# A change to a kernel

A Trainium2 kernel in Tile. Each change is traced through the code before it is run; then its result is given, and at the end why.

## The inputs

From the reference program:

~~~python
D_MODEL = 1024
BATCH = 1
SEQ = 1024
DEPTH = 1
DEC_BATCH = 1
DEC_SEQ = 64
PAST_LEN = 512
CHUNK = 64
D_MIX = D_MODEL
D_A = 3 * D_MIX // 8
D_B = D_MIX // 4
D_C = D_MIX - D_A - D_B
HGRN_HEAD = 64
HGRN_HEADS = D_A // HGRN_HEAD
HGRN_BLOCK = 16
S5_GROUP = 16
S5_GROUPS = D_B // S5_GROUP
S5_STATE = 64
LRU_BLOCK = 64
LRU_HEADS = D_C // LRU_BLOCK
CONV_W = 4
LRU_C = 8.0
D_FF = -(-8 * D_MODEL // (3 * 256)) * 256
D_IN = 4 * D_A + D_B + 2 * D_C
EPS = 1e-6
kernel_name = "hymba_hgrn2_s5_rglru_stream_step"
F32 = jnp.float32
_first_inputs = setup_inputs
_narrow_inputs = setup_inputs
~~~

The reference program's inputs, by name, type and shape:

~~~text
x_prompt: float32 [1, 1024, 1024]
x_sample: float32 [1, 64, 1024]
state_hgrn: float32 [1, 1, 6, 64, 64]
state_s5_re: float32 [1, 1, 16, 64]
state_s5_im: float32 [1, 1, 16, 64]
state_rglru: float32 [1, 1, 384]
cache_conv: float32 [1, 1, 3, 384]
norm_mix: float32 [1, 1024]
w_in: float32 [1, 1024, 2560]
hgrn_lb: float32 [1, 384]
hgrn_norm: float32 [1, 384]
s5_lam_re: float32 [1, 16, 64]
s5_lam_im: float32 [1, 16, 64]
s5_log_dt: float32 [1, 16]
s5_b_re: float32 [1, 16, 64, 16]
s5_b_im: float32 [1, 16, 64, 16]
s5_c_re: float32 [1, 16, 16, 64]
s5_c_im: float32 [1, 16, 16, 64]
s5_d: float32 [1, 256]
s5_w_glu: float32 [1, 256, 256]
s5_b_glu: float32 [1, 256]
s5_norm: float32 [1, 256]
lru_conv_w: float32 [1, 4, 384]
lru_conv_b: float32 [1, 384]
lru_wa: float32 [1, 6, 64, 64]
lru_ba: float32 [1, 384]
lru_wx: float32 [1, 6, 64, 64]
lru_bx: float32 [1, 384]
lru_lam: float32 [1, 384]
lru_norm: float32 [1, 384]
w_out: float32 [1, 1024, 1024]
norm_ffn: float32 [1, 1024]
w_ffn_gate: float32 [1, 1024, 2816]
w_ffn_up: float32 [1, 1024, 2816]
w_ffn_down: float32 [1, 2816, 1024]
norm_final: float32 [1024]
~~~

## The kernel

This version passes the check below. Parts that the changes do not touch are left out, as marked.

~~~python
import math
from contextlib import ExitStack
import concourse.bass as bass
import concourse.tile as tile
from concourse import mybir
from concourse._compat import with_exitstack
from concourse.masks import make_identity
F32 = mybir.dt.float32
F32R = mybir.dt.float32r
BF16 = mybir.dt.bfloat16
I32 = mybir.dt.int32
AF = mybir.ActivationFunctionType
OP = mybir.AluOpType
PSUM = bass.MemoryType.PSUM
D = 1024
NK = 8
SEQ = 1024
DEC = 64
DA, DB, DC = 384, 256, 384
DIN = 2560
DFF = 2816
EPS = 1e-6
TMAX = 384
NCOL = 137
NSLOT = 138
SAMP = 129
GELU_S = math.sqrt(2.0 / math.pi)
RSQRT_SEED = float(0x5F3759DF)
TINY = 1e-30
WPRIO = 400
E_MAX = 1e19
GELU_C = 0.044715
GROUPS = [
# ... lines 34 to 38 left out
def trunk(ctx: ExitStack, tc: tile.TileContext, I: dict, O: list):
    nc = tc.nc
    V, A, G, PE = nc.vector, nc.scalar, nc.gpsimd, nc.tensor
    tt = V.tensor_tensor
    ts = V.tensor_scalar
    stt = V.scalar_tensor_tensor
    (y_p, y_s, hg_p, sr_p, si_p, lru_p, cv_p, hg_s, sr_s, si_s, lru_s, cv_s) = O
    def mm(out, lhsT, rhs, start=True, stop=True, **kw):
        PE.matmul(out, lhsT, rhs, start=start, stop=stop, **kw)
    const = ctx.enter_context(tc.tile_pool(name="const", bufs=1))
    wp = ctx.enter_context(tc.tile_pool(name="wp", bufs=3))
    xin = ctx.enter_context(tc.tile_pool(name="xin", bufs=3))
    dram = ctx.enter_context(tc.tile_pool(name="dram", bufs=2, space=bass.MemoryType.DRAM))
    big = ctx.enter_context(tc.tile_pool(name="big", bufs=6))
    ident = const.tile([128, 128], F32, name="ident")
    make_identity(nc, ident)
    eps = const.tile([128, 1], F32, name="eps")
    V.memset(eps, EPS)
    ones_d = const.tile([128, 128], F32, name="ones_d")
    V.memset(ones_d, 1.0 / D)
    tiny = const.tile([128, 1], F32, name="tiny")
    V.memset(tiny, TINY)
    cols = const.tile([128, 128], F32, name="cols")
    COL = {}
    small = const.tile([128, 16], F32, name="small")
    def col(name, i, n=1):
        c = COL[name] + i
        return cols[:, c:c + n]
    def x_src(grp):
        for s0, n, kind in grp["segs"]:
            for o in range(0, n, 128):
                w = min(128, n - o)
                src = I["x_prompt"][0] if kind == "p" else I["x_sample"][0]
                r0 = grp["tok"] + s0 + o if kind == "p" else o
                yield s0 + o, w, src[r0:r0 + w, :]
    def y_dst(grp):
        for s0, n, kind in grp["segs"]:
            for o in range(0, n, 128):
                w = min(128, n - o)
                dst = y_p[0] if kind == "p" else y_s[0]
                r0 = grp["tok"] + s0 + o if kind == "p" else o
                yield s0 + o, w, dst[r0:r0 + w, :]
    def weights(src, r0, nk, c0):
        with tc.high_priority(offset=WPRIO):
            return weights_(src, r0, nk, c0)
    def weights_(src, r0, nk, c0):
        parts = []
        for h0 in range(0, nk, 4):
            n = min(4, nk - h0)
            raw = wp.tile([128, 4, 128], F32, tag="raw", name="raw", bufs=4)
            hi = wp.tile([128, 4, 128], F32R, tag="whi", name="whi", bufs=4)
            lo = wp.tile([128, 4, 128], F32R, tag="wlo", name="wlo", bufs=4)
# ... lines 91 to 98 left out
    def dense(out, parts, acts):
        n = len(parts)
        for k in range(n):
            wh, wl = parts[k]
            ah, al = acts(k)
            mm(out, wh, ah, start=(k == 0), stop=False)
            mm(out, wh, al, start=False, stop=False)
            mm(out, wl, ah, start=False, stop=(k == n - 1))
    chain = [None]
    NOSYNC = mybir.DependencyInfo(mybir.DependencyClass.NoSync, mybir.DependencyReason.DATA)
    def act(out, in_, func, **kw):
        ins = A.activation(out, in_, func, **kw).ins
        if chain[0] is not None:
            tc.add_manual_dep(ins, chain[0].name, NOSYNC, reason="table order")
        chain[0] = ins
    def newton_rsqrt(y, x, t):
        ts(y.bitcast(I32), x.bitcast(I32), -0.5, RSQRT_SEED, op0=OP.mult, op1=OP.add)
        for _ in range(3):
            tt(t, y, y, op=OP.mult)
            stt(t, t, -0.5, x, op0=OP.mult, op1=OP.mult)
            stt(y, t, 1.5, y, op0=OP.add, op1=OP.mult)
    x1, x2, mhl, sums = {}, {}, {}, {}
    def bigtile(name, dt=F32R):
        return big.tile([128, NK, TMAX], dt, tag="big", name=name)
    def mixsplit(gi, tiles):
        T = GROUPS[gi]["T"]
        mh, ml = mhl[gi] = tiles
        for k in range(NK):
            A.copy(mh[:, k, :T], mix[gi][:, k, :T])
            tt(ml[:, k, :T], mix[gi][:, k, :T], mh[:, k, :T].bitcast(F32), op=OP.subtract)
    def outproj(gi, pool, xpool, xtag, pst, psd):
        grp = GROUPS[gi]
        T = grp["T"]
        mh, ml = mhl[gi]
        xs = []
        for off, n, src in x_src(grp):
            x = xin.tile([128, D], F32, tag="x", name="x")
            nc.sync.dma_start(x[:n], src)
            xs.append((off, n, x))
        sacc = pool.tile([128, TMAX], F32, tag="sacc", name="sacc")
        sums[gi] = (sacc, pst, xpool, xtag)
        for dm in range(NK):
            parts = weights(I["w_out"][0], 0, NK, 128 * dm)
            pt = pst()
            for off, n, x in xs:
                PE.transpose(pt[:, off:off + n], x[:n, dm * 128:(dm + 1) * 128], ident[:n, :n])
            xT = xpool.tile([128, TMAX], F32, tag=xtag, name="xT", bufs=2)
            A.copy(xT[:, :T], pt[:, :T])
            o = psd()
            dense(o[:, :T], parts, lambda k: (mh[:, k, :T], ml[:, k, :T]))
            xo = x1[gi][:, dm, :T]
            tt(xo, o[:, :T], xT[:, :T], op=OP.add)
            if dm == 0:
                A.activation(sacc[:, :T], xo, AF.Square)
            else:
                A.activation(xT[:, :T], xo, AF.Square)
                tt(sacc[:, :T], sacc[:, :T], xT[:, :T], op=OP.add)
            yield
    def norm2(gi):
        T = GROUPS[gi]["T"]
        sacc, pst, pool, tag = sums[gi]
        pn = pst()
        mm(pn[:, :T], ones_d, sacc[:, :T])
        ms = pool.tile([128, TMAX], F32, tag=tag, name="ms", bufs=2)
        ts(ms[:, :T], pn[:, :T], EPS, None, op0=OP.add)
        nt = pool.tile([128, TMAX], F32, tag=tag, name="nt", bufs=2)
        newton_rsqrt(sacc[:, :T], ms[:, :T], nt[:, :T])
    def x2prep(gi, pool, tiles):
        T = GROUPS[gi]["T"]
        sacc = sums[gi][0]
        xh, xl = x2[gi] = tiles
        for k in range(NK):
            t_ = pool.tile([128, TMAX], F32, tag="xT", name="xT", bufs=2)
            stt(t_[:, :T], x1[gi][:, k, :T], col("nf", k), sacc[:, :T], op0=OP.mult, op1=OP.mult)
            A.copy(xh[:, k, :T], t_[:, :T])
            tt(xl[:, k, :T], t_[:, :T], xh[:, k, :T].bitcast(F32), op=OP.subtract)
    with ExitStack() as ph1:
        p1 = ph1.enter_context(tc.tile_pool(name="p1", bufs=1))
        ps = ph1.enter_context(tc.tile_pool(name="ps", bufs=1, space=PSUM))
        def ps_mm():
            return ps.tile([128, 512], F32, tag="mm", name="mm", bufs=3)
        def ps_mx():
            return ps.tile([128, 512], F32, tag="mx", name="mx", bufs=2)
        def ps_A():
            return ps.tile([128, 2, 512], F32, tag="pA", name="pA", bufs=1)
        rows = p1.tile([128, 128], F32, tag="rows", name="rows")
        nrow = 8
        ldt = p1.tile([8, 2], F32, tag="ldt", name="ldt")
        nc.scalar.dma_start(ldt, I["s5_log_dt"].rearrange("a (j q) -> (a j) q", q=2))
        V.tensor_copy(rows[0:8, :].rearrange("r (q p) -> r q p", q=2),
                      ldt[:, :, None].to_broadcast([8, 2, 64]))
        COL["dt"] = 0
        flat = [
            ("nm", I["norm_mix"].rearrange("a (r c) -> (a r) c", c=128), 8),
            ("lb", I["hgrn_lb"].rearrange("a (r c) -> (a r) c", c=128), 3),
            ("hn", I["hgrn_norm"].rearrange("a (r c) -> (a r) c", c=128), 3),
            ("s5d", I["s5_d"].rearrange("a (r c) -> (a r) c", c=128), 2),
            ("s5b", I["s5_b_glu"].rearrange("a (r c) -> (a r) c", c=128), 2),
            ("s5n", I["s5_norm"].rearrange("a (r c) -> (a r) c", c=128), 2),
            ("cw", I["lru_conv_w"].rearrange("a j (r c) -> (a j r) c", c=128), 12),
            ("cb", I["lru_conv_b"].rearrange("a (r c) -> (a r) c", c=128), 3),
            ("ba", I["lru_ba"].rearrange("a (r c) -> (a r) c", c=128), 3),
            ("bx", I["lru_bx"].rearrange("a (r c) -> (a r) c", c=128), 3),
# ... lines 202 to 204 left out
            ("h0", I["state_rglru"].rearrange("a b (r c) -> (a b r) c", c=128), 3),
            ("cc", I["cache_conv"].rearrange("a b j (r c) -> (a b j r) c", c=128), 9),
            ("lre", I["s5_lam_re"].rearrange("a (j q) p -> (a j) (q p)", q=2), 8),
            ("lim", I["s5_lam_im"].rearrange("a (j q) p -> (a j) (q p)", q=2), 8),
            ("sr", I["state_s5_re"].rearrange("a b (j q) p -> (a b j) (q p)", q=2), 8),
            ("si", I["state_s5_im"].rearrange("a b (j q) p -> (a b j) (q p)", q=2), 8),
        ]
        for i, (name, ap, n) in enumerate(flat):
            COL[name] = nrow
            nc.scalar.dma_start(rows[nrow:nrow + n, :], ap)
            nrow += n
        pr = ps_mm()
        PE.transpose(pr[:, :nrow], rows[:nrow, :], ident[:nrow, :nrow])
        V.tensor_copy(cols[:, :nrow], pr[:, :nrow])
        us = big.tile([128, 2, 8, NCOL], F32, tag="big", name="us")
        G.memset(us[:, :, :, 128:129], 0.0)
        mix = {}
        xn = {}
        def phase0(gi):
            grp = GROUPS[gi]
            T = grp["T"]
            hi = big.tile([128, NK, TMAX], F32R, tag="big", name=f"xh{gi}")
            lo = big.tile([128, NK, TMAX], F32R, tag="big", name=f"xl{gi}")
            xn[gi] = (hi, lo)
            xs = []
            sq = xin.tile([128, 12], F32, tag="ss", name="ss", bufs=2)
            V.memset(sq, 1.0)
            for i, (off, n, src) in enumerate(x_src(grp)):
                x = xin.tile([128, D], F32, tag="x", name="x")
                nc.sync.dma_start(x[:n], src)
                A.activation(hi[:n].rearrange("p k t -> p (k t)")[:, :D], x[:n], AF.Square,
                             accum_out=sq[:n, i:i + 1])
                xs.append((off, n, x))
                yield
            ts(sq[:, 0:3], sq[:, 0:3], 1.0 / D, EPS, op0=OP.mult, op1=OP.add)
            newton_rsqrt(sq[:, 3:6], sq[:, 0:3], sq[:, 6:9])
            for i, (off, n, x) in enumerate(xs):
                ts(x[:n], x[:n], sq[:n, 3 + i:4 + i], None, op0=OP.mult)
            for k in range(NK):
                pt = ps_mm()
                for off, n, x in xs:
                    PE.transpose(pt[:, off:off + n], x[:n, k * 128:(k + 1) * 128], ident[:n, :n])
                A.activation(hi[:, k, :T], pt[:, :T], AF.Copy, scale=col("nm", k))
                stt(lo[:, k, :T], pt[:, :T], col("nm", k), hi[:, k, :T].bitcast(F32),
                    op0=OP.mult, op1=OP.subtract)
                yield
        def proj(gi, c0):
            T = GROUPS[gi]["T"]
            hi, lo = xn[gi]
            parts = weights(I["w_in"][0], 0, NK, c0)
            o = ps_mm()
            dense(o[:, :T], parts, lambda k: (hi[:, k, :T], lo[:, k, :T]))
            return o[:, :T]
        def uproj(gi):
            grp = GROUPS[gi]
            for m in range(2):
                o = proj(gi, 1536 + 128 * m)
                for s0, n, kind in grp["segs"]:
                    c0 = grp["cb"] if kind == "p" else SAMP
                    V.tensor_copy(us[:, m, :, c0:c0 + n // 8],
                                  o[:, s0:s0 + n].rearrange("p (c t) -> p t c", t=8))
                yield
        def inproj(gi, push):
            grp = GROUPS[gi]
            T = grp["T"]
            def tile_(name, w=TMAX):
                return p1.tile([128, w], F32, tag=name, name=name, bufs=2)
            for p in range(3):
                o = proj(gi, 1792 + 128 * p)
                xr = tile_("xr", TMAX + 6)
                off = 0
                for s0, n, kind in grp["segs"]:
                    if kind == "p":
                        V.tensor_copy(xr[:, off:off + 3], tail[:, p, :])
                    else:
                        c = COL["cc"]
                        V.tensor_copy(xr[:, off:off + 3], cols[:, c + p:c + p + 7:3])
                    A.copy(xr[:, off + 3:off + 3 + n], o[:, s0:s0 + n])
                    if kind == "p":
                        V.tensor_copy(tail[:, p, :], xr[:, off + n:off + n + 3])
                        if gi == 2:
                            V.tensor_copy(fin[:, 19 + p:19 + p + 7:3], xr[:, off + n:off + n + 3])
                    else:
                        V.tensor_copy(fin[:, 47 + p:47 + p + 7:3], xr[:, off + n:off + n + 3])
                    off += n + 3
                yield
                o = proj(gi, 2176 + 128 * p)
                gr, t1 = tile_("gr"), p1.tile([128, 3 * NCOL], F32, tag="sgt", name="gt")
                A.activation(t1[:, :T], o, AF.Square)
                ts(t1[:, :T], t1[:, :T], GELU_C, 1.0, op0=OP.mult, op1=OP.add)
                tt(t1[:, :T], o, t1[:, :T], op=OP.mult)
                act(t1[:, :T], t1[:, :T], AF.Tanh, scale=GELU_S)
                stt(gr[:, :T], t1[:, :T], 1.0, o, op0=OP.add, op1=OP.mult)
                yield
                o = proj(gi, 384 + 128 * p)
                e = tile_("f")
                act(e[:, :T], o, AF.Exp, scale=-1.0)
                yield
                o = proj(gi, 128 * p)
                q = tile_("q")
                A.copy(q[:, :T], o)
                yield
                o = proj(gi, 768 + 128 * p)
                v = tile_("v")
                A.copy(v[:, :T], o)
                yield
                o = proj(gi, 1152 + 128 * p)
                g = tile_("g")
                act(g[:, :T], o, AF.Tanh, scale=0.5)
                stt(g[:, :T], g[:, :T], 1.0, o, op0=OP.add, op1=OP.mult)
                push(unit(gi, p, e, q, v, g, xr, gr))
                yield
        pending = []
        def flush_ln():
            todo = pending[:]
            pending.clear()
            for ap, _ in todo:
                act(ap, ap, AF.Ln, bias=eps, scale=1.0)
            return todo
        def flush_exp(todo):
            for ap, done in todo:
                act(ap, ap, AF.Exp, scale=-0.5)
                done()
        def unit(gi, p, f, q, v, g, xr, gr):
            grp = GROUPS[gi]
            T = grp["T"]
            nch = T // 64
            def tmp(name):
                return p1.tile([128, TMAX], F32, tag=name, name=name, bufs=1)
            def v3(t_, n):
                return t_[:, :T].rearrange("p (b i) -> p b i", i=n)
            xc, la, r, t1 = tmp("xc"), tmp("la"), tmp("lr"), xr
            off = 0
            for s0, n, kind in grp["segs"]:
                o = xc[:, s0:s0 + n]
                ts(o, xr[:, off:off + n], col("cw", p), col("cb", p), op0=OP.mult, op1=OP.add)
                for j in range(1, 4):
                    stt(o, xr[:, off + j:off + j + n], col("cw", 3 * j + p), o,
# ... lines 343 to 396 left out
                def lru_done():
                    for j in range(3):
                        o = mix[gi][:, 5 + j, :T]
                        stt(o, o, hc[:, 9 + j:10 + j], lsq[:, :T], op0=OP.mult, op1=OP.mult)
# ... lines 401 to 412 left out
            yield
            def odd(t_):
                return t_[:, :T].rearrange("p (b z i) -> p b z i", z=2, i=16)[:, :, 1, :]
            def even(t_):
                return t_[:, :T].rearrange("p (b z i) -> p b z i", z=2, i=16)[:, :, 0, :]
            def half(t_, n=TMAX // 2):
                return t_[:, :T // 2].rearrange("p (b i) -> p b i", i=16)
            def second(t_):
                return t_[:, :T].rearrange("p (c z i) -> p c z i", z=2, i=32)[:, :, 1, :]
            def first(t_):
                return t_[:, :T].rearrange("p (c z i) -> p c z i", z=2, i=32)[:, :, 0, :]
            def half32(t_):
                return t_[:, :T // 2].rearrange("p (c i) -> p c i", i=32)
            q32, q64, k64 = (p1.tile([128, TMAX // 2], F32, tag=n, name=n) for n in ("q32", "q64", "k64"))
            eh = p1.tile([128, TMAX // 2], F32, tag="eh", name="eh", bufs=2)
            act(half(eh), odd(G16), AF.Exp)
            tt(half(q32), odd(q), half(eh), op=OP.mult)
            eh = p1.tile([128, TMAX // 2], F32, tag="eh", name="eh", bufs=2)
# ... lines 431 to 435 left out
            eh = p1.tile([128, TMAX // 2], F32, tag="eh", name="eh", bufs=2)
            act(half32(eh), second(G32), AF.Exp)
            tt(half32(q64), second(q), half32(eh), op=OP.mult)
            eh = p1.tile([128, TMAX // 2], F32, tag="eh", name="eh", bufs=2)
# ... lines 440 to 455 left out
            vt = p1.tile([128, 3, 128], F32, tag="vt", name="vt")
            kt = p1.tile([128, 3, 128], F32, tag="kt", name="kt")
# ... lines 458 to 498 left out
            po = ps.tile([128, 512], F32, tag="po", name="po", bufs=1)
# ... lines 500 to 505 left out
            S = St[p]
            for c in range(nch):
# ... lines 508 to 520 left out
                if not seg_s:
                    S["cur"] = 1 - S["cur"]
                if gi == 2 and c >= nch - 2:
                    dst = hg_s if seg_s else hg_p
                    for h in range(2):
                        hs = slice(64 * h, 64 * h + 64)
                        nc.gpsimd.dma_start(dst[0, 0, 2 * p + h], nxt[hs, hs])
                yield
            sq = p1.tile([128, TMAX], F32, tag="sqn", name="sqn", bufs=2)
            A.activation(sq[:, :T], po[:, :T], AF.Square)
            om = mix[gi][:, p, :T]
            stt(om, po[:, :T], hc[:, p:p + 1], g[:, :T], op0=OP.mult, op1=OP.mult)
            pn = ps_mx()
            mm(pn[:, :T], ones_h, sq[:, :T])
            A.copy(sq[:, :T], pn[:, :T])
            pending.append((sq[:, :T], lambda: tt(om, om, sq[:, :T], op=OP.mult)))
            yield
        ck = p1.tile([128, 30, 8], F32, tag="ck", name="ck")
        PW = p1.tile([128, 2, 9, 8], F32, tag="PW", name="PW")
        def cmul(o_r, o_i, a_r, a_i, b_r, b_i, t1, t2, eng=None):
            f = (eng or V).tensor_tensor
            f(t1, a_r, b_r, op=OP.mult)
            f(t2, a_i, b_i, op=OP.mult)
            f(o_r, t1, t2, op=OP.subtract)
            f(t1, a_r, b_i, op=OP.mult)
            f(t2, a_i, b_r, op=OP.mult)
            f(o_i, t1, t2, op=OP.add)
        S5 = {}
        def s5_params():
# ... lines 550 to 569 left out
            t3 = p1.tile([128, 3, 8], F32, tag="ct3", name="ct3")
            ti = p1.tile([128, 8], I32, tag="cti", name="cti")
# ... lines 572 to 629 left out
            ta, tb = ck[:, 26:30, :], p1.tile([128, 4, 8], F32, tag="ctb", name="ctb")
# ... lines 631 to 637 left out
        def t2k(name, shape, **kw):
            return p1.tile(shape, F32, tag=name, name=name, **kw)
        def s5_setup(qd):
            js = slice(2 * qd, 2 * qd + 2)
            gs = slice(4 * qd, 4 * qd + 4)
            def gsl(ap):
                return ap[0].rearrange("(j q) p n -> q p j n", q=2)
            br, bi = t2k("sbr", [128, 2, 16]), t2k("sbi", [128, 2, 16])
# ... lines 646 to 664 left out
            t2 = t2k("st2", [128, 2, 9, 16])
            def bc(ap):
                return ap[:, js, None].to_broadcast([128, 2, 16])
            cmul(bbr, bbi, bc(S5["gr"]), bc(S5["gi"]), br, bi, t1[:, :, 0, :], t2[:, :, 0, :])
            yield
            car, cai = t2k("scar", [128, 2, 9, 16]), t2k("scai", [128, 2, 9, 16])
            def pw(i):
                return PW[:, i, :, js].rearrange("p k j -> p j k")[:, :, :, None].to_broadcast([128, 2, 9, 16])
            def cb(ap):
                return ap[:, :, None, :].to_broadcast([128, 2, 9, 16])
            for j in range(2):
# ... lines 676 to 684 left out
            MV = t2k("sMV", [128, 2, 2, 128])
# ... lines 686 to 715 left out
            MT = t2k("sMT", [128, 4, 128])
# ... lines 717 to 752 left out
        def s5_run(qd):
# ... lines 754 to 757 left out
            ud = dram.tile([4, 8, 16, NCOL], F32, tag="ud", name="ud")
# ... lines 759 to 762 left out
            X = [t2k(f"sX{i}", [128, 2, NSLOT]) for i in range(2)]
# ... lines 764 to 780 left out
            H = []
# ... lines 782 to 814 left out
            yd = dram.tile([4, 8, 16, NCOL], F32, tag="yd", name="yd")
# ... lines 816 to 819 left out
        def s5_post():
            for ci, (a, b) in enumerate(((0, 3), (3, 6), (6, 8))):
# ... lines 822 to 844 left out
                sq = p1.tile([128, 4 * NCOL], F32, tag=("sU2", "sysb", "sMV")[ci], name="sq")
# ... lines 846 to 850 left out
                mm(pn[:, :w], ones_b, sq[:, :w])
                A.copy(sq[:, :w], pn[:, :w])
                def done(a=a, b=b, w=w, z=z, sq=sq):
                    sv = sq[:, :w].rearrange("p (t c) -> p t c", c=NCOL)
                    for gi in range(3):
                        grp = GROUPS[gi]
                        for m in range(2):
                            for s0, n, kind in grp["segs"]:
                                c0 = grp["cb"] if kind == "p" else SAMP
                                cs = slice(c0, c0 + n // 8)
                                stt(mix[gi][:, 3 + m, s0:s0 + n].rearrange("p (c t) -> p t c", t=8)[:, a:b, :],
                                    z[m][:, :, cs], hc[:, 14 + m:15 + m], sv[:, :, cs],
                                    op0=OP.mult, op1=OP.mult)
                pending.append((sq[:, :w], done))
                yield
        def run(g):
            for _ in g:
                pass
        class Side:
            def __init__(self, rate):
                self.q, self.rate, self.acc = [], rate, 0.0
            def push(self, g):
                self.q.append(g)
            def advance(self):
                while self.q:
                    try:
                        next(self.q[0])
                        return True
                    except StopIteration:
                        self.q.pop(0)
                return False
            def step(self):
                self.acc += self.rate
                while self.acc >= 1.0:
                    self.acc -= 1.0
                    if not self.advance():
                        self.acc = 0.0
                        return
        mixers, s5s = Side(3.5), Side(2.3)
        def drive(main):
            for _ in main:
                mixers.step()
                s5s.step()
        run(phase0(2))
        run(uproj(2))
        lbv, oml, spn = small[:, 0:3], small[:, 3:6], small[:, 6:9]
        e0, e1, e2 = small[:, 9:12], small[:, 12:15], p1.tile([128, 3], F32, tag="e2", name="e2")
        tt(e0, col("lb", 0, 3), col("lb", 0, 3), op=OP.subtract)
        act(e0, e0, AF.Exp)
        V.reciprocal(e1, e0)
        tt(e0, e0, e1, op=OP.mult)
        tt(lbv, e0, e0, op=OP.subtract)
        ts(oml, lbv, -1.0, 1.0, op0=OP.mult, op1=OP.add)
        ts(e0, col("lam", 0, 3), -1.0, None, op0=OP.mult)
        tt(e1, col("lam", 0, 3), e0, op=OP.min)
        act(e1, e1, AF.Exp)
        ts(e2, e1, 2.0, None, op0=OP.add)
        V.reciprocal(e2, e2)
        tt(e1, e1, e2, op=OP.mult)
        tt(e2, e1, e1, op=OP.mult)
        acc = p1.tile([128, 3], F32, tag="e3", name="e3")
# ... lines 912 to 915 left out
        tt(acc, acc, e1, op=OP.mult)
        ts(e0, e0, 0.0, None, op0=OP.max)
        stt(spn, acc, 2.0, e0, op0=OP.mult, op1=OP.add)
        sp4 = p1.tile([128, 6], F32, tag="sp8", name="sp4")
        ts(sp4[:, 0:3], spn, 4.0, None, op0=OP.mult)
        ts(sp4[:, 3:6], spn, -4.0, None, op0=OP.mult)
        hc = p1.tile([128, 16], F32, tag="hc", name="hc")
# ... lines 923 to 928 left out
        ones_h = p1.tile([128, 128], F32, tag="ones_h", name="ones_h")
# ... lines 930 to 932 left out
        ones_b = p1.tile([128, 128], F32, tag="ones_b", name="ones_b")
        V.memset(ones_b, 1.0 / (16 * DB))
        ones_c = p1.tile([128, 128], F32, tag="ones_c", name="ones_c")
        V.memset(ones_c, 1.0 / (4 * DC))
        smask = {}
        for n in (16, 32, 64):
            smask[n] = p1.tile([128, TMAX], BF16, tag=f"sm{n}", name=f"sm{n}")
            G.memset(smask[n], 1.0)
            G.memset(smask[n].rearrange("p (b i) -> p b i", i=n)[:, :, 0:1], 0.0)
        cidx = p1.tile([128, 64], I32, tag="qm", name="cidx")
        ridx = p1.tile([128, 64], I32, tag="km", name="ridx")
        m16 = p1.tile([128, 64], I32, tag="m16", name="m16")
        m32 = p1.tile([128, 32], I32, tag="m32", name="m32")
        mt = p1.tile([128, 64], I32, tag="qs", name="mt")
        mf = p1.tile([128, 64], F32, tag="ks", name="mf")
        mg = p1.tile([128, 64], F32, tag="vt", name="mg")
# ... lines 949 to 951 left out
        tt(mf, cidx, ridx, op=OP.is_ge)
        ts(cidx, cidx, 4, None, op0=OP.arith_shift_right)
        ts(ridx, ridx, 4, None, op0=OP.arith_shift_right)
        tt(mg, cidx, ridx, op=OP.is_equal)
        tt(m16, mf, mg, op=OP.mult)
        ts(mt, ridx, 1, None, op0=OP.bitwise_or)
        tt(mf, cidx, mt, op=OP.is_equal)
        tt(mg, mt, ridx, op=OP.is_gt)
        tt(mt, mf, mg, op=OP.mult)
        V.tensor_copy(m32.rearrange("p (a b) -> p a b", a=2),
                      mt.rearrange("p (a z b) -> p a z b", a=2, z=2)[:, :, 1, :])
        am = p1.tile([128, 2, 3, 128], F32, tag="am", name="am")
        G.memset(am, 0.0)
        k32 = p1.tile([128, TMAX], F32, tag="k32", name="k32")
        G.memset(k32, 0.0)
        St = []
        for p in range(3):
            l = []
            for i in range(3):
                t_ = p1.tile([128, 128], F32, tag=f"S{p}{i}", name=f"S{p}{i}")
# ... lines 972 to 977 left out
        wab = p1.tile([128, 3, 128], F32, tag="wab", name="wab")
        wxb = p1.tile([128, 3, 128], F32, tag="wxb", name="wxb")
# ... lines 980 to 986 left out
        wglu = p1.tile([128, 2, 256], F32, tag="wglu", name="wglu")
        nc.scalar.dma_start(wglu, I["s5_w_glu"][0].rearrange("(k p) c -> p k c", p=128))
        tail = p1.tile([128, 3, 3], F32, tag="tail", name="tail")
        G.memset(tail, 0.0)
        hlast = p1.tile([128, 3], F32, tag="hlast", name="hlast")
        G.memset(hlast, 0.0)
        fin = p1.tile([128, 56], F32, tag="fin", name="fin")
        lsq = p1.tile([128, TMAX], F32, tag="lsq", name="lsq")
        dsrc = t2k("dsrc", [16, 16])
        nc.scalar.dma_start(dsrc, I["s5_d"][0].rearrange("(g n) -> g n", n=16))
        drep = t2k("rows", [16, 8, 16])
        V.tensor_copy(drep, dsrc[:, None, :].to_broadcast([16, 8, 16]))
        pd_ = ps_mm()
        PE.transpose(pd_[:, :16], drep.rearrange("g t n -> g (t n)"), ident[:16, :16])
        dcol = t2k("dcol", [128, 16])
        V.tensor_copy(dcol, pd_[:, :16])
        s5s.push(s5_params())
        s5s.push(s5_setup(0))
        for gi in (1, 0):
            run(phase0(gi))
            drive(uproj(gi))
        for gi in range(3):
            mix[gi] = big.tile([128, NK, TMAX], F32, tag="big", name=f"mix{gi}")
        s5s.push(s5_run(0))
        for qd in range(1, 4):
            s5s.push(s5_setup(qd))
            s5s.push(s5_run(qd))
        s5s.push(s5_post())
        for gi in range(3):
            if gi:
                run(phase0(gi))
            drive(inproj(gi, mixers.push))
        while s5s.advance():
            pass
        mixers.rate = 6.0
        mixsplit(0, (bigtile("mh0"), bigtile("ml0")))
        x1[0] = bigtile("x1_0", F32)
        drive(outproj(0, const, p1, "xr", ps_mm, ps_mm))
        while mixers.advance():
            pass
        flush_exp(flush_ln())
        norm2(0)
        pf = ps_mm()
        PE.transpose(pf[:56, :128], fin, ident)
        frow = p1.tile([128, 128], F32, tag="rows", name="frow")
        V.tensor_copy(frow[:56, :], pf[:56, :128])
        for b, (a_, b_, c_, d_) in ((0, (sr_p, si_p, lru_p, cv_p)), (28, (sr_s, si_s, lru_s, cv_s))):
            nc.gpsimd.dma_start(a_.rearrange("a b (j q) p -> (a b j) (q p)", q=2), frow[b:b + 8, :])
            nc.gpsimd.dma_start(b_.rearrange("a b (j q) p -> (a b j) (q p)", q=2), frow[b + 8:b + 16, :])
            nc.gpsimd.dma_start(c_.rearrange("a b (r c) -> (a b r) c", c=128), frow[b + 16:b + 19, :])
            nc.gpsimd.dma_start(d_.rearrange("a b j (r c) -> (a b j r) c", c=128), frow[b + 19:b + 28, :])
    p2 = ctx.enter_context(tc.tile_pool(name="p2", bufs=1))
    ps2 = ctx.enter_context(tc.tile_pool(name="ps2", bufs=1, space=PSUM))
    def ps_t():
        return ps2.tile([128, 512], F32, tag="pt", name="pt", bufs=2)
    def ps_d():
        return ps2.tile([128, 512], F32, tag="pd", name="pd", bufs=2)
    def extile(name, dt=F32R):
        return p2.tile([128, NK, GROUPS[2]["T"]], dt, tag="ex", name=name, bufs=2)
    x1[1] = p2.tile([128, NK, TMAX], F32, name="x1_1")
    x1[2] = p2.tile([128, NK, GROUPS[2]["T"]], F32, name="x1_2")
    mixsplit(1, (bigtile("mh1"), bigtile("ml1")))
    x2prep(0, p2, (bigtile("x2h0"), bigtile("x2l0")))
    for _ in outproj(1, p2, p2, "xT", ps_t, ps_d):
        pass
    mixsplit(2, (extile("mh2"), extile("ml2")))
    norm2(1)
    x2prep(1, p2, (bigtile("x2h1"), bigtile("x2l1")))
    for _ in outproj(2, p2, p2, "xT", ps_t, ps_d):
        pass
    norm2(2)
    x2prep(2, p2, (bigtile("x2h2"), extile("x2l2")))
    nfb = xin.tile([128, D], F32, tag="x", name="nfb")
    nc.sync.dma_start(nfb, bass.AP(tensor=I["norm_final"].tensor, offset=I["norm_final"].offset,
                                     ap=[[0, 128], [1, D]]))
    ffg = [5, 5, 4, 4, 4]
    f0 = 0
    for fi, nf in enumerate(ffg):
        hid = []
        for m in range(f0, f0 + nf):
            wg = weights(I["w_ffn_gate"][0], 0, NK, 128 * m)
            wu = weights(I["w_ffn_up"][0], 0, NK, 128 * m)
            hh = p2.tile([128, SEQ + DEC], F32R, tag="hh", name="hh", bufs=5)
            hl = p2.tile([128, SEQ + DEC], F32R, tag="hl", name="hl", bufs=5)
            hid.append((hh, hl))
            for gi, grp in enumerate(GROUPS):
                T, t0 = grp["T"], grp["tok"]
                xh, xl = x2[gi]
                pg = ps2.tile([128, 512], F32, tag="pg", name="pg", bufs=2)
                dense(pg[:, :T], wg, lambda k: (xh[:, k, :T], xl[:, k, :T]))
                pu = ps2.tile([128, 512], F32, tag="pu", name="pu", bufs=2)
                dense(pu[:, :T], wu, lambda k: (xh[:, k, :T], xl[:, k, :T]))
                s_ = p2.tile([128, TMAX], F32, tag="xT", name="sil", bufs=2)
                A.activation(s_[:, :T], pg[:, :T], AF.Silu)
                tt(s_[:, :T], pu[:, :T], s_[:, :T], op=OP.mult)
                A.copy(hh[:, t0:t0 + T], s_[:, :T])
                tt(hl[:, t0:t0 + T], s_[:, :T], hh[:, t0:t0 + T].bitcast(F32), op=OP.subtract)
        last = fi == len(ffg) - 1
        def down(parts, gi, dm):
            T, t0 = GROUPS[gi]["T"], GROUPS[gi]["tok"]
            o = ps_d()
            dense(o[:, :T], parts, lambda k: (hid[k][0][:, t0:t0 + T], hid[k][1][:, t0:t0 + T]))
            tt(x1[gi][:, dm, :T], o[:, :T], x1[gi][:, dm, :T], op=OP.add)
        if not last:
            for dm in range(NK):
                parts = weights(I["w_ffn_down"][0], 128 * f0, nf, 128 * dm)
                for gi in range(3):
                    down(parts, gi, dm)
        else:
            for gi, grp in enumerate(GROUPS):
# ... lines 1097 to 1099 left out
                for off, n, dst in y_dst(grp):
                    hv = []
                    sc = xin.tile([128, 4], F32, tag="fs", name="fs", bufs=2)
                    yt = xin.tile([128, D], F32, tag="x", name="yt")
# ... lines 1104 to 1118 left out
_INS = ['x_prompt', 'x_sample', 'state_hgrn', 'state_s5_re', 'state_s5_im', 'state_rglru', 'cache_conv',
# ... lines 1120 to 1123 left out
_OUTS = [(1, 1024, 1024), (1, 64, 1024),
         (1, 1, 6, 64, 64), (1, 1, 16, 64), (1, 1, 16, 64), (1, 1, 384), (1, 1, 3, 384),
         (1, 1, 6, 64, 64), (1, 1, 16, 64), (1, 1, 16, 64), (1, 1, 384), (1, 1, 3, 384)]
def kernel(**inputs):
# ... lines 1128 to 1133 left out
    for name in _INS:
        a = _np.ascontiguousarray(inputs[name])
        arrays[f"in_{name}_dram"] = a
        args[name] = nc.dram_tensor(f"in_{name}_dram", a.shape, mybir.dt.from_np(a.dtype),
                                    kind="ExternalInput").ap()
    outs = [nc.dram_tensor(f"out_{i}_dram", s, F32, kind="ExternalOutput").ap()
# ... lines 1140 to 1145 left out
~~~

## The check

Each version is built for the chip and then run in the instruction-level simulator with its race detector on. The run must end, and the outputs must be finite and agree with the reference within bounds. A version can fail by a data race, a semaphore race, a deadlock, NaN or inf, wrong values, a read of memory that it has not written, or a refusal by the build. The simulator fills memory that was never written with NaN and refuses most reads of bytes that still belong to an earlier tile. Tile gives a tile its slot at its first write; tiles of one tag take their slots in the order in which the code first writes them, while other ready work may be reordered; a deadlock over slots is found when the kernel is built.

## Change 1, to the kernel above

~~~diff
--- before.py
+++ after.py
@@ -142,7 +142,7 @@
             pt = pst()
             for off, n, x in xs:
                 PE.transpose(pt[:, off:off + n], x[:n, dm * 128:(dm + 1) * 128], ident[:n, :n])
-            xT = xpool.tile([128, TMAX], F32, tag=xtag, name="xT", bufs=2)
+            xT = xpool.tile([128, TMAX], F32, tag=xtag, name="xT", bufs=2 if xpool is not pool else 4)
             A.copy(xT[:, :T], pt[:, :T])
             o = psd()
             dense(o[:, :T], parts, lambda k: (mh[:, k, :T], ml[:, k, :T]))
@@ -159,19 +159,28 @@
         sacc, pst, pool, tag = sums[gi]
         pn = pst()
         mm(pn[:, :T], ones_d, sacc[:, :T])
-        ms = pool.tile([128, TMAX], F32, tag=tag, name="ms", bufs=2)
+        ms = pool.tile([128, TMAX], F32, tag=tag, name="ms", bufs=2 if gi == 0 else 4)
         ts(ms[:, :T], pn[:, :T], EPS, None, op0=OP.add)
-        nt = pool.tile([128, TMAX], F32, tag=tag, name="nt", bufs=2)
+        nt = pool.tile([128, TMAX], F32, tag=tag, name="nt", bufs=2 if gi == 0 else 4)
         newton_rsqrt(sacc[:, :T], ms[:, :T], nt[:, :T])
     def x2prep(gi, pool, tiles):
         T = GROUPS[gi]["T"]
         sacc = sums[gi][0]
         xh, xl = x2[gi] = tiles
         for k in range(NK):
-            t_ = pool.tile([128, TMAX], F32, tag="xT", name="xT", bufs=2)
+            t_ = pool.tile([128, TMAX], F32, tag="xT", name="xT", bufs=4)
             stt(t_[:, :T], x1[gi][:, k, :T], col("nf", k), sacc[:, :T], op0=OP.mult, op1=OP.mult)
             A.copy(xh[:, k, :T], t_[:, :T])
             tt(xl[:, k, :T], t_[:, :T], xh[:, k, :T].bitcast(F32), op=OP.subtract)
+            yield
+    def weave(*gens):
+        gens = list(gens)
+        while gens:
+            for g in gens[:]:
+                try:
+                    next(g)
+                except StopIteration:
+                    gens.remove(g)
     with ExitStack() as ph1:
         p1 = ph1.enter_context(tc.tile_pool(name="p1", bufs=1))
         ps = ph1.enter_context(tc.tile_pool(name="ps", bufs=1, space=PSUM))
@@ -182,14 +191,7 @@
         def ps_A():
             return ps.tile([128, 2, 512], F32, tag="pA", name="pA", bufs=1)
         rows = p1.tile([128, 128], F32, tag="rows", name="rows")
-        nrow = 8
-        ldt = p1.tile([8, 2], F32, tag="ldt", name="ldt")
-        nc.scalar.dma_start(ldt, I["s5_log_dt"].rearrange("a (j q) -> (a j) q", q=2))
-        V.tensor_copy(rows[0:8, :].rearrange("r (q p) -> r q p", q=2),
-                      ldt[:, :, None].to_broadcast([8, 2, 64]))
-        COL["dt"] = 0
         flat = [
-            ("nm", I["norm_mix"].rearrange("a (r c) -> (a r) c", c=128), 8),
             ("lb", I["hgrn_lb"].rearrange("a (r c) -> (a r) c", c=128), 3),
             ("hn", I["hgrn_norm"].rearrange("a (r c) -> (a r) c", c=128), 3),
             ("s5d", I["s5_d"].rearrange("a (r c) -> (a r) c", c=128), 2),
@@ -209,13 +211,16 @@
             ("sr", I["state_s5_re"].rearrange("a b (j q) p -> (a b j) (q p)", q=2), 8),
             ("si", I["state_s5_im"].rearrange("a b (j q) p -> (a b j) (q p)", q=2), 8),
         ]
-        for i, (name, ap, n) in enumerate(flat):
+        nrow = 8
+        for name, ap, n in flat:
             COL[name] = nrow
-            nc.scalar.dma_start(rows[nrow:nrow + n, :], ap)
             nrow += n
+        nmr = p1.tile([8, 128], F32, tag="scl", name="nmr")
+        nc.scalar.dma_start(nmr, I["norm_mix"].rearrange("a (r c) -> (a r) c", c=128))
         pr = ps_mm()
-        PE.transpose(pr[:, :nrow], rows[:nrow, :], ident[:nrow, :nrow])
-        V.tensor_copy(cols[:, :nrow], pr[:, :nrow])
+        PE.transpose(pr[:, :8], nmr, ident[:8, :8])
+        nmc = p1.tile([128, 8], F32, tag="nmc", name="nmc")
+        V.tensor_copy(nmc, pr[:, :8])
         us = big.tile([128, 2, 8, NCOL], F32, tag="big", name="us")
         G.memset(us[:, :, :, 128:129], 0.0)
         mix = {}
@@ -244,8 +249,8 @@
                 pt = ps_mm()
                 for off, n, x in xs:
                     PE.transpose(pt[:, off:off + n], x[:n, k * 128:(k + 1) * 128], ident[:n, :n])
-                A.activation(hi[:, k, :T], pt[:, :T], AF.Copy, scale=col("nm", k))
-                stt(lo[:, k, :T], pt[:, :T], col("nm", k), hi[:, k, :T].bitcast(F32),
+                A.activation(hi[:, k, :T], pt[:, :T], AF.Copy, scale=nmc[:, k:k + 1])
+                stt(lo[:, k, :T], pt[:, :T], nmc[:, k:k + 1], hi[:, k, :T].bitcast(F32),
                     op0=OP.mult, op1=OP.subtract)
                 yield
         def proj(gi, c0):
@@ -259,10 +264,11 @@
             grp = GROUPS[gi]
             for m in range(2):
                 o = proj(gi, 1536 + 128 * m)
-                for s0, n, kind in grp["segs"]:
-                    c0 = grp["cb"] if kind == "p" else SAMP
-                    V.tensor_copy(us[:, m, :, c0:c0 + n // 8],
-                                  o[:, s0:s0 + n].rearrange("p (c t) -> p t c", t=8))
+                with tc.high_priority(offset=WPRIO):
+                    for s0, n, kind in grp["segs"]:
+                        c0 = grp["cb"] if kind == "p" else SAMP
+                        V.tensor_copy(us[:, m, :, c0:c0 + n // 8],
+                                      o[:, s0:s0 + n].rearrange("p (c t) -> p t c", t=8))
                 yield
         def inproj(gi, push):
             grp = GROUPS[gi]
@@ -271,47 +277,53 @@
                 return p1.tile([128, w], F32, tag=name, name=name, bufs=2)
             for p in range(3):
                 o = proj(gi, 1792 + 128 * p)
-                xr = tile_("xr", TMAX + 6)
-                off = 0
-                for s0, n, kind in grp["segs"]:
-                    if kind == "p":
-                        V.tensor_copy(xr[:, off:off + 3], tail[:, p, :])
-                    else:
-                        c = COL["cc"]
-                        V.tensor_copy(xr[:, off:off + 3], cols[:, c + p:c + p + 7:3])
-                    A.copy(xr[:, off + 3:off + 3 + n], o[:, s0:s0 + n])
-                    if kind == "p":
-                        V.tensor_copy(tail[:, p, :], xr[:, off + n:off + n + 3])
-                        if gi == 2:
-                            V.tensor_copy(fin[:, 19 + p:19 + p + 7:3], xr[:, off + n:off + n + 3])
-                    else:
-                        V.tensor_copy(fin[:, 47 + p:47 + p + 7:3], xr[:, off + n:off + n + 3])
-                    off += n + 3
+                with tc.high_priority(offset=WPRIO):
+                    xr = tile_("xr", TMAX + 6)
+                    off = 0
+                    for s0, n, kind in grp["segs"]:
+                        if kind == "p":
+                            V.tensor_copy(xr[:, off:off + 3], tail[:, p, :])
+                        else:
+                            c = COL["cc"]
+                            V.tensor_copy(xr[:, off:off + 3], cols[:, c + p:c + p + 7:3])
+                        A.copy(xr[:, off + 3:off + 3 + n], o[:, s0:s0 + n])
+                        if kind == "p":
+                            V.tensor_copy(tail[:, p, :], xr[:, off + n:off + n + 3])
+                            if gi == 2:
+                                V.tensor_copy(fin[:, 19 + p:19 + p + 7:3], xr[:, off + n:off + n + 3])
+                        else:
+                            V.tensor_copy(fin[:, 47 + p:47 + p + 7:3], xr[:, off + n:off + n + 3])
+                        off += n + 3
                 yield
                 o = proj(gi, 2176 + 128 * p)
-                gr, t1 = tile_("gr"), p1.tile([128, 3 * NCOL], F32, tag="sgt", name="gt")
-                A.activation(t1[:, :T], o, AF.Square)
-                ts(t1[:, :T], t1[:, :T], GELU_C, 1.0, op0=OP.mult, op1=OP.add)
-                tt(t1[:, :T], o, t1[:, :T], op=OP.mult)
-                act(t1[:, :T], t1[:, :T], AF.Tanh, scale=GELU_S)
-                stt(gr[:, :T], t1[:, :T], 1.0, o, op0=OP.add, op1=OP.mult)
+                with tc.high_priority(offset=WPRIO):
+                    gr, t1 = tile_("gr"), p1.tile([128, 3 * NCOL], F32, tag="sgt", name="gt")
+                    A.activation(t1[:, :T], o, AF.Square)
+                    ts(t1[:, :T], t1[:, :T], GELU_C, 1.0, op0=OP.mult, op1=OP.add)
+                    tt(t1[:, :T], o, t1[:, :T], op=OP.mult)
+                    act(t1[:, :T], t1[:, :T], AF.Tanh, scale=GELU_S)
+                    stt(gr[:, :T], t1[:, :T], 1.0, o, op0=OP.add, op1=OP.mult)
                 yield
                 o = proj(gi, 384 + 128 * p)
-                e = tile_("f")
-                act(e[:, :T], o, AF.Exp, scale=-1.0)
+                with tc.high_priority(offset=WPRIO):
+                    e = tile_("f")
+                    act(e[:, :T], o, AF.Exp, scale=-1.0)
                 yield
                 o = proj(gi, 128 * p)
-                q = tile_("q")
-                A.copy(q[:, :T], o)
+                with tc.high_priority(offset=WPRIO):
+                    q = tile_("q")
+                    A.copy(q[:, :T], o)
                 yield
                 o = proj(gi, 768 + 128 * p)
-                v = tile_("v")
-                A.copy(v[:, :T], o)
+                with tc.high_priority(offset=WPRIO):
+                    v = tile_("v")
+                    A.copy(v[:, :T], o)
                 yield
                 o = proj(gi, 1152 + 128 * p)
-                g = tile_("g")
-                act(g[:, :T], o, AF.Tanh, scale=0.5)
-                stt(g[:, :T], g[:, :T], 1.0, o, op0=OP.add, op1=OP.mult)
+                with tc.high_priority(offset=WPRIO):
+                    g = tile_("g")
+                    act(g[:, :T], o, AF.Tanh, scale=0.5)
+                    stt(g[:, :T], g[:, :T], 1.0, o, op0=OP.add, op1=OP.mult)
                 push(unit(gi, p, e, q, v, g, xr, gr))
                 yield
         pending = []
@@ -324,7 +336,9 @@
         def flush_exp(todo):
             for ap, done in todo:
                 act(ap, ap, AF.Exp, scale=-0.5)
-                done()
+                g = done()
+                if g is not None:
+                    s5s.push(g)
         def unit(gi, p, f, q, v, g, xr, gr):
             grp = GROUPS[gi]
             T = grp["T"]
@@ -533,7 +547,7 @@
             pn = ps_mx()
             mm(pn[:, :T], ones_h, sq[:, :T])
             A.copy(sq[:, :T], pn[:, :T])
-            pending.append((sq[:, :T], lambda: tt(om, om, sq[:, :T], op=OP.mult)))
+            pending.append((sq[:, :T], lambda: tt(om, om, sq[:, :T], op=OP.mult) and None))
             yield
         ck = p1.tile([128, 30, 8], F32, tag="ck", name="ck")
         PW = p1.tile([128, 2, 9, 8], F32, tag="PW", name="PW")
@@ -861,6 +875,7 @@
                                 stt(mix[gi][:, 3 + m, s0:s0 + n].rearrange("p (c t) -> p t c", t=8)[:, a:b, :],
                                     z[m][:, :, cs], hc[:, 14 + m:15 + m], sv[:, :, cs],
                                     op0=OP.mult, op1=OP.mult)
+                            yield
                 pending.append((sq[:, :w], done))
                 yield
         def run(g):
@@ -893,8 +908,18 @@
                 s5s.step()
         run(phase0(2))
         run(uproj(2))
+        ldt = p1.tile([8, 2], F32, tag="ldt", name="ldt")
+        nc.sync.dma_start(ldt, I["s5_log_dt"].rearrange("a (j q) -> (a j) q", q=2))
+        V.tensor_copy(rows[0:8, :].rearrange("r (q p) -> r q p", q=2),
+                      ldt[:, :, None].to_broadcast([8, 2, 64]))
+        COL["dt"] = 0
+        for i, (name, ap, n) in enumerate(flat):
+            (nc.gpsimd if i % 2 else nc.sync).dma_start(rows[COL[name]:COL[name] + n, :], ap)
+        pr = ps_mm()
+        PE.transpose(pr[:, :nrow], rows[:nrow, :], ident[:nrow, :nrow])
+        V.tensor_copy(cols[:, :nrow], pr[:, :nrow])
         lbv, oml, spn = small[:, 0:3], small[:, 3:6], small[:, 6:9]
-        e0, e1, e2 = small[:, 9:12], small[:, 12:15], p1.tile([128, 3], F32, tag="e2", name="e2")
+        e0, e1, e2 = small[:, 9:12], small[:, 12:15], p1.tile([128, 3], F32, tag="e2b", name="e2")
         tt(e0, col("lb", 0, 3), col("lb", 0, 3), op=OP.subtract)
         act(e0, e0, AF.Exp)
         V.reciprocal(e1, e0)
@@ -1005,8 +1030,6 @@
         for gi in (1, 0):
             run(phase0(gi))
             drive(uproj(gi))
-        for gi in range(3):
-            mix[gi] = big.tile([128, NK, TMAX], F32, tag="big", name=f"mix{gi}")
         s5s.push(s5_run(0))
         for qd in range(1, 4):
             s5s.push(s5_setup(qd))
@@ -1015,6 +1038,11 @@
         for gi in range(3):
             if gi:
                 run(phase0(gi))
+            if gi == 0:
+                mix[0] = bigtile("mix0", F32)
+            if gi == 1:
+                mix[1] = bigtile("mix1", F32)
+                mix[2] = bigtile("mix2", F32)
             drive(inproj(gi, mixers.push))
         while s5s.advance():
             pass
@@ -1046,16 +1074,12 @@
     x1[1] = p2.tile([128, NK, TMAX], F32, name="x1_1")
     x1[2] = p2.tile([128, NK, GROUPS[2]["T"]], F32, name="x1_2")
     mixsplit(1, (bigtile("mh1"), bigtile("ml1")))
-    x2prep(0, p2, (bigtile("x2h0"), bigtile("x2l0")))
-    for _ in outproj(1, p2, p2, "xT", ps_t, ps_d):
-        pass
+    weave(outproj(1, p2, p2, "xT", ps_t, ps_d), x2prep(0, p2, (bigtile("x2h0"), bigtile("x2l0"))))
     mixsplit(2, (extile("mh2"), extile("ml2")))
     norm2(1)
-    x2prep(1, p2, (bigtile("x2h1"), bigtile("x2l1")))
-    for _ in outproj(2, p2, p2, "xT", ps_t, ps_d):
-        pass
+    weave(outproj(2, p2, p2, "xT", ps_t, ps_d), x2prep(1, p2, (bigtile("x2h1"), bigtile("x2l1"))))
     norm2(2)
-    x2prep(2, p2, (bigtile("x2h2"), extile("x2l2")))
+    weave(x2prep(2, p2, (bigtile("x2h2"), extile("x2l2"))))
     nfb = xin.tile([128, D], F32, tag="x", name="nfb")
     nc.sync.dma_start(nfb, bass.AP(tensor=I["norm_final"].tensor, offset=I["norm_final"].offset,
                                      ap=[[0, 128], [1, D]]))
@@ -1076,7 +1100,7 @@
                 dense(pg[:, :T], wg, lambda k: (xh[:, k, :T], xl[:, k, :T]))
                 pu = ps2.tile([128, 512], F32, tag="pu", name="pu", bufs=2)
                 dense(pu[:, :T], wu, lambda k: (xh[:, k, :T], xl[:, k, :T]))
-                s_ = p2.tile([128, TMAX], F32, tag="xT", name="sil", bufs=2)
+                s_ = p2.tile([128, TMAX], F32, tag="xT", name="sil", bufs=4)
                 A.activation(s_[:, :T], pg[:, :T], AF.Silu)
                 tt(s_[:, :T], pu[:, :T], s_[:, :T], op=OP.mult)
                 A.copy(hh[:, t0:t0 + T], s_[:, :T])
~~~

### Trace

1. The hunks in order, without judgement.
 - `outproj`: tag `xT`/`xr` gets `bufs=4` where `xpool is pool`, else 2.
 - `norm2` and `x2prep`: the same tag at 2 or 4 slots. `x2prep` becomes a generator with 8 yields, and `weave` is new.
 - Parameters: the `nm` rows move to `nmr` (tag `scl`) and `nmc`; the load of `rows` and the write of `cols` move behind `uproj(2)`.
 - `phase0` reads `nmc`.
 - `uproj` and `inproj` copies are wrapped in `high_priority`.
 - `flush_exp` pushes returned generators to `s5s`; the unit's lambda gains `and None`; the S5 `done` yields.
 - `e2` gets tag `e2b`.
 - `mix` tiles (tag `big`, 6 slots) are made later, through `bigtile`.
 - Tail: `outproj(1)` is woven with `x2prep(0)`, and `outproj(2)` with `x2prep(1)`. `sil` gets 4 slots.

2. Slot counts. For gi=0 the call is `outproj(0, const, p1, "xr", ...)`: pool and xpool differ, so 2, matching `tile_("xr")` and `norm2(0)`. For gi=1,2 both are `p2`, so 4, matching `norm2`, `x2prep` and `sil`. Every use of p2 tag `xT` agrees at 4.

3. Space in the tail, bytes per partition:
 - `big`: 6·8·384·4 = 73728.
 - `wp`: 3·4·2048 = 24576.
 - `xin` `x`: 3·4096 = 12288, plus `ss` 96 and `fs` 32 before padding.
 - The token total is 1088 and `TMAX` is 384, so with the other two groups at 384 group 2 has T=320. This gives `ex` 2·10240 = 20480, `x1_1` 12288, `x1_2` 10240.
 - `hh` and `hl`: 10·4352 = 43520.
 - `xT`: 4·1536 = 6144. `sacc` in p2: 1536.
 - `const`: ident, ones_d and cols 1536, `sacc` 1536, small items about 160 with padding.
 The sum is about 208160, against about 208 KiB usable by the Trainium skill's SBUF page. It fits by about 4.7 KB on printed lines. Lines 1097 to 1099 and 1104 to 1118 are left out and could hold small tiles; no refusal follows from what is printed.

4. Are `nmc` and `cols` written before their reads? `nmr` is loaded by DMA in full, [8,128]. The transpose takes `ident[:8, :8]` and writes `pr[:, :8]`, and `V.tensor_copy(nmc, pr[:, :8])` precedes `run(phase0(2))`. The first `col(...)` read is `tt(e0, col("lb", 0, 3), ...)`, traced after the new copy into `cols[:, :nrow]`. `phase0` and `uproj` use no `col`. Rows 0 to 7 come from `ldt`. Rows 8 onward come from the `flat` loop with `COL[name]` starting at 8, the same running total as `nrow`. `nmc[:, k:k + 1]` is a [128,1] fp32 SBUF scalar, legal on both engines. Closed by the order of the moved block before `lbv`.

5. Are the S5 generators ever run? A `done` pushed after the last `s5s.advance()` would leave `mix[:, 3:5]` unwritten. `mixsplit(0, ...)` reads all k of `mix[0]`, and in the old code each S5 `done` had to be called before it. No mixer advances between the end of `drive(inproj(2))` and `mixsplit(0)`, so every such call falls in a drive or in the S5 drain. `while s5s.advance()` then drains what was pushed. Lines of `s5_post` and the unit's flush point are left out, but this order does not depend on them. `tt(...) and None` gives None for an ordinary instruction object, and `lru_done` has no printed return. A late `z` read against a hidden reuse of its tag cannot be settled and is not counted.

6. `big` slots with the delayed `mix`. During `inproj(0)`: us, xh0, xl0, mix0. At `phase0(1)` xh0/xl0 have no later readers: us, mix0, xh1, xl1, then mix1. At `phase0(2)` xh1/xl1 are finished: us, mix0, mix1, mix2, xh2, xl2, six at most. Then mix0, mix1, mix2, mh0, ml0, x1_0 are six. In the tail, x1_0, mix2, mh1, ml1, x2h0, x2l0 are six. No cycle arises. `mix[1]` and `mix[2]` exist before `inproj(1)` pushes any unit using them. S5 `done` needs them too; the count of hidden S5 steps is not printed, but four setup/run pairs precede it at 2.3 per main step.

7. First weave: `outproj(1)` with `x2prep(0)`. The argument order creates the generators, and the body of `outproj` runs first. It makes `sacc` in p2. `x2prep(0)` reads `sums[0][0]`, which is the `sacc` made with `pool=const`. These are different pools, so nothing competes for that slot. Each `xT` and `t_` ends within its own trip. The chain into sacc1 is free, because p2's `sacc` had no previous tile. This weave closes.

8. Second weave: `weave(outproj(2, p2, p2, ...), x2prep(1, p2, ...))`. The line `sacc = pool.tile([128, TMAX], F32, tag="sacc", name="sacc")` gives no `bufs`, and p2 was opened with `bufs=1`. So sacc1 (from `outproj(1)`, rewritten by `norm2(1)`) and sacc2 share one slot. Who still reads sacc1? `x2prep(1)`: `sacc = sums[gi][0]` and, for k = 0..7, `stt(t_, x1[1][:, k], col("nf", k), sacc, ...)`. These reads used to be finished before `outproj(2)` began; now they are interleaved with it.

9. Trips by hand. Could sacc2 merely wait for those eight reads?
 - First writes of tag `xT`, in order: X0, t0, X1, t1, X2, t2, ..., X7, t7, with 4 slots. The two `norm2(1)` tiles before them end without sacc2.
 - dm=0: X0 is copied and read by `tt(xo, o, xT)`, then is free. `A.activation(sacc[:, :T], xo, AF.Square)` is the first write of sacc2; it waits for sacc1's release, hence for the `stt` of k=7.
 - k=0: t0 is written, copied and subtracted, then free.
 - dm=1: X1 receives the Square and is read by `tt(sacc, sacc, xT, op=OP.add)`. That read needs sacc2 from dm=0, so X1 stays held. t1 passes.
 - dm=2, 3: X2 and X3 are held likewise; t2 and t3 use the last free slot in turn.
 - dm=4: X4 takes that fourth slot and is held.
 - k=4: t4 needs an `xT` slot. All four belong to X1, X2, X3, X4.
 t4 to t7 cannot be written, so sacc1's last reads cannot happen, sacc1 is not released, sacc2 cannot be written, and X1 to X4 are not freed.

10. Can reordering break the cycle? t4 to t7 would have to take slots ahead of X4 and its successors, but tiles of one tag are first written in code order. X1 to X4 precede t4, and each is freed only by an add behind the sacc2 write. The four slots do not reach t7, the sixteenth tile. The engines play no part, so no priority changes this.

11. Remaining: `weave(x2prep(2, ...))` runs alone and drains fully, reading sacc2 with no successor in the tag. The `sil` tiles come afterwards. Both close.

12. Weighing. The parameter move, the `big` rotation and the space close on printed lines; the S5 generators leave only hidden tags open. The second weave holds a certain cycle between the single p2 `sacc` slot and the four `xT` slots, on every schedule. It is met when slots are assigned during the build, before any simulated value exists. The forecast is a deadlock over slots.

Verdict before the run: it deadlocks (chance of passing: 3 in 100).

### Result

The version deadlocked.

~~~text
DeadlockException: Deadlock detected!
Tile nfb_7327 (needed by I-7328, InstDMACopy from kernel.py::1084) is waiting for a slot of tag 'x' of pool 'xin' (bufs=3); all of that tag's slots are held by x_6872, x_6874, x_6876.
Tile sacc_6878 (needed by I-6923, InstActivation from kernel.py::152) is waiting for a slot of tag 'sacc' (without tag= or offset=, a tile's tag is its name) of pool 'p2' (bufs=1); all of that tag's slots are held by sacc_6437.
Tile xT_7124 (needed by I-7125, InstTensorScalarPtr from kernel.py::172) is waiting for a slot of tag 'xT' (without tag= or offset=, a tile's tag is its name) of pool 'p2' (bufs=4); all of that tag's slots are held by xT_6944, xT_6994, xT_7044, xT_7094.
Tile pt_7240 (needed by I-7241, InstMatmult from kernel.py::144) is waiting for a slot of tag 'pt' (without tag= or offset=, a tile's tag is its name) of pool 'ps2' (bufs=2); all of that tag's slots are held by pt_7140, pt_7190.
Tile pd_7246 (needed by I-7247, InstMatmult from kernel.py::47) is waiting for a slot of tag 'pd' (without tag= or offset=, a tile's tag is its name) of pool 'ps2' (bufs=2); all of that tag's slots are held by pd_7146, pd_7196.
Tile whi_7342 (needed by I-7345, InstTensorCopy from kernel.py::94) is waiting for a slot of tag 'whi' (without tag= or offset=, a tile's tag is its name) of pool 'wp' (bufs=4); all of that tag's slots are held by whi_7229, whi_7235, whi_7330, whi_7336.
Tile raw_7532 (needed by I-7535, InstDMACopy from kernel.py::92) is waiting for a slot of tag 'raw' (without tag= or offset=, a tile's tag is its name) of pool 'wp' (bufs=4); all of that tag's slots are held by raw_7341, raw_7347, raw_7520, raw_7526.
If the tiles on a line above must be live at the same time, raise bufs= for their tag or give some of them another tag.
  line 1165, in kernel: with _tile.TileContext(nc) as tc:
~~~

## Trying a fix

Steps 8 to 10 found it: `sacc_6878` is sacc2 waiting on sacc1, `sacc_6437`; `xT_7124` is t4, behind X1 to X4 (`xT_6944` to `xT_7094`). Sacc2 needs another slot; `const`'s finished `sacc` adds no bytes, but the `xT` count must then follow `gi`.

~~~diff
--- before.py
+++ after.py
@@ -143,5 +143,5 @@
             for off, n, x in xs:
                 PE.transpose(pt[:, off:off + n], x[:n, dm * 128:(dm + 1) * 128], ident[:n, :n])
-            xT = xpool.tile([128, TMAX], F32, tag=xtag, name="xT", bufs=2 if xpool is not pool else 4)
+            xT = xpool.tile([128, TMAX], F32, tag=xtag, name="xT", bufs=2 if gi == 0 else 4)
             A.copy(xT[:, :T], pt[:, :T])
             o = psd()
@@ -1078,5 +1078,5 @@
     mixsplit(2, (extile("mh2"), extile("ml2")))
     norm2(1)
-    weave(outproj(2, p2, p2, "xT", ps_t, ps_d), x2prep(1, p2, (bigtile("x2h1"), bigtile("x2l1"))))
+    weave(outproj(2, const, p2, "xT", ps_t, ps_d), x2prep(1, p2, (bigtile("x2h1"), bigtile("x2l1"))))
     norm2(2)
     weave(x2prep(2, p2, (bigtile("x2h2"), extile("x2l2"))))
~~~

The `const` slot's last reads are in `x2prep(0)`, traced within the first weave and independent of `outproj(2)`. Sacc2 can therefore be written while `x2prep(1)` still reads sacc1, and each `xT` tile ends in its own trip. Both tags keep consistent counts and no space is added. The six `big` slots still suffice. What remains is a fault hidden behind the deadlock, likely in the deferred S5 generators or a left-out tag; that risk is moderate. Chance of passing: 80 in 100.

The patched version passed the check.

The run confirms that sacc2 in `const`'s slot ends the deadlock and that nothing it hid fails this check; the patched version was not run on a chip. Tying X1 to X4 to `xT_6944` to `xT_7094` rests on tile numbering, so it is likely. The patch cures the fault for the check and keeps the weave; sacc2 now waits for sacc0's reads, finished earlier in the code. Tracing `x2prep(1)` whole before `outproj(2)`, as the passing kernel does, would also remove this cycle, but it gives up the second weave.

## Why change 1 failed

The rule is Tile's: tiles of one tag are first written in code order, and a slot is free only after all accessors of its earlier tile.

The same `sacc` line stands in the passing kernel. There `x2prep(1, ...)` was traced whole before `outproj(2, ...)`, so its eight `t_` tiles preceded every `xT` of `outproj(2)`, and the last reads of the old `sacc` never waited behind them.

On a chip. The build stops while the instructions are being ordered, so no program exists and nothing reaches a chip.

The trace in hindsight. Steps 8 and 9 decided it. One detail of step 9 is false: "t2 and t3 use the last free slot in turn". At t2 only X1 and X2 are held for good, so two of the four slots remain; only t3, behind X3, is left with one. The finding is unaffected.

Step 3 recounts to about 208160 and about 4,700 bytes spare, but it assumed 384 for two groups, whose `GROUPS` lines are left out, and could not see lines 1097 to 1099 and 1104 to 1118. Steps 5 and 6 rested partly on the left-out S5 lines. The patched version, which adds no bytes, passed, so the doubts on space, the `big` rotation, the pushed `done` generators and the moved parameter loads are settled under this check.

To carry over. When two tile-producing loops that ran one after the other are interleaved, check every tag in which the second needs a slot that a tile still read by the first holds; here that tag had one slot. Then count how many slots of any other tag they share the second holds while it waits. If that leaves none for the tiles the first needs before its last read, neither can go on.
